# A change to a kernel

A Trainium2 kernel in raw Bass. Each change is traced through the code before it is run; then its result is given, and at the end why.

## The inputs

From the reference program:

~~~python
D_MODEL = 1024
BATCH = 1
SEQ = 256
DEPTH = 1
DEC_BATCH = 1
DEC_SEQ = 512
PAST_LEN = 128
D_REC = 512
N_REC_HEADS = 8
REC_HEAD = D_REC // N_REC_HEADS
CONV_W = 4
CONV_LEFT = 2
LRU_C = 8.0
D_SGU = 512
N_SGU_HEADS = 8
SGU_HEAD = D_SGU // N_SGU_HEADS
CHUNK = 128
D_MIX = D_REC + D_SGU
D_IN = 2 * D_REC + 2 * D_SGU
N_GROUPS = 4
N_EXP_PER_GROUP = 4
N_EXPERTS = N_GROUPS * N_EXP_PER_GROUP
TOP_K = 2
D_EXPERT = 512
D_PLE = 256
EPS = 1e-6
kernel_name = "hymba_style_rglru_sgu_hiermoe_encoder"
~~~

The reference program's inputs, by name, type and shape:

~~~text
x_prompt: float32 [1, 256, 1024]
x_sample: float32 [1, 512, 1024]
p_prompt: float32 [1, 1, 256, 256]
p_sample: float32 [1, 1, 512, 256]
g_mix: float32 [1, 1024]
w_in: float32 [1, 1024, 2048]
conv_w: float32 [1, 4, 512]
conv_b: float32 [1, 512]
lru_w_a: float32 [1, 2, 8, 64, 64]
lru_b_a: float32 [1, 2, 512]
lru_w_x: float32 [1, 2, 8, 64, 64]
lru_b_x: float32 [1, 2, 512]
lru_lambda: float32 [1, 2, 512]
sgu_ln_g: float32 [1, 512]
sgu_ln_b: float32 [1, 512]
sgu_w_s: float32 [1, 8, 128, 128]
sgu_b_s: float32 [1, 8, 128]
g_rec_out: float32 [1, 512]
g_sgu_out: float32 [1, 512]
w_out: float32 [1, 1024, 1024]
g_ffn: float32 [1, 1024]
w_router_group: float32 [1, 1024, 4]
b_router_group: float32 [1, 4]
w_router_expert: float32 [1, 1024, 16]
b_router_expert: float32 [1, 16]
w_exp_gate: float32 [1, 16, 1024, 512]
w_exp_up: float32 [1, 16, 1024, 512]
w_exp_down: float32 [1, 16, 512, 1024]
g_ple: float32 [1, 1024]
w_ple_gate: float32 [1, 1024, 1024]
w_ple_proj: float32 [1, 256, 1024]
g_final: float32 [1024]
~~~

## The kernel

This version passes the check below. Parts that the changes do not touch are left out, as marked.

~~~python
from contextlib import ExitStack
# ... lines 2 to 7 stand in the diff
ACT = mybir.ActivationFunctionType
AX = mybir.AxisListType
P = 128
D = 1024
KD = D // P
NPROMPT, NSAMPLE = 256, 512
NTOK = NPROMPT + NSAMPLE
NT = NTOK // P
SEGS = [(0, NPROMPT), (NPROMPT, NSAMPLE)]
DR = 512
C4 = DR // P
NH = 8
HD = DR // NH
NG, NEG = 4, 4
NE = NG * NEG
# ... lines 23 to 28 left out
MAX_OVER = 2 * NTOK // CAP
# ... lines 30 to 34 left out
CONV_W, CONV_B, B_A, B_X, LAM, G_REC, G_SGU, B_S = 0, 16, 20, 28, 36, 44, 48, 52
NPAR = 60
def hybrid_encoder_kernel(nc, x_prompt, x_sample, p_prompt, p_sample, g_mix, w_in, conv_w, conv_b, lru_w_a,
                          lru_b_a, lru_w_x, lru_b_x, lru_lambda, sgu_ln_g, sgu_ln_b, sgu_w_s, sgu_b_s,
                          g_rec_out, g_sgu_out, w_out, g_ffn, w_router_group, b_router_group,
                          w_router_expert, b_router_expert, w_exp_gate, w_exp_up, w_exp_down, g_ple,
                          w_ple_gate, w_ple_proj, g_final, y_prompt, y_sample):
    n2_dram = nc.dram_tensor("n2_scratch", (NTOK, D), F32, kind="Internal").ap()
    y_dram = nc.dram_tensor("y_scratch", (NSLOT, D), F32, kind="Internal").ap()
    def token_rows(prompt, sample, i):
        src, at = (prompt, i) if i < 2 else (sample, i - 2)
        return src[at * P:(at + 1) * P, :]
    with ExitStack() as ctx:
        def sb(name, shape, dt=F32):
# ... lines 49 to 60 stand in the diff
        early = ring[:, 5, :]
        wbd = early[:, 0:2048]
        w_s = early[:, 2048:3072].rearrange("p (h s) -> p h s", h=NH)
# ... lines 64 to 70 stand in the diff
        gr = regN[:, 0:C4 * NTOK].rearrange("p (c t) -> p c t", c=C4)
        TR, TI, A0, TT, HF = (regR[:, j * NTOK:(j + 1) * NTOK] for j in range(5))
        xc = regX[:, :].rearrange("p (c t) -> p c t", c=C4)
        ident = sb("ident", [P, P])
        zeros = sb("zeros", [P, 512])
        ones = sb("ones", [P, 2])
        gB = sb("gB", [P, D])
        par_rows = regR[0:NPAR, 0:P]
        chan = sb("chan", [P, NPAR])
        wr = sb("wr", [P, KD, NG + NE])
        br = sb("br", [P, NG + NE])
        tri = sb("tri", [P, P], BF16)
        onesb = sb("onesb", [P, P], BF16)
        tokid = sb("tokid", [P, NT, 2], BF16)
        iota = sb("iota", [P, CAP])
        iota16 = sb("iota16", [P, NE])
        iota4 = sb("iota4", [P, 4])
        small = sb("small", [P, 400])
        rankm = sb("rankm", [P, NE + 2, NT])
        table = sb("table", [P, 64], I32)
        slots = sb("slots", [P, 2, NT], I32)
        idsi = sb("idsi", [P, 2, 2], I32)
        idsf = sb("idsf", [P, 2, 2])
# ... lines 94 to 97 left out
        def tiny(n):
            at = taken[0]
# ... lines 100 to 105 left out
        at = 0
# ... lines 107 to 120 left out
        gF = regR[:, 2048:2048 + D]
        pp_sb = [ring[:, 0, n * 512:(n + 1) * 512] if n < 8 else ring[:, 3, (n - 4) * 512:(n - 3) * 512] for n in range(2 * NT)]
        silu = regR[:, 0:F4 * CAP].rearrange("p (f s) -> p f s", f=F4)
        hid = regR[:, F4 * CAP:2 * F4 * CAP].rearrange("p (f s) -> p f s", f=F4)
        bank = [ctx.enter_context(nc.psum_tensor(f"bank{b}", [P, 512], F32)) for b in range(8)]
        x_in = [sem(f"x_in{i}") for i in range(NT)]
        ring_in = [sem(f"ring_in{s}") for s in range(6)]
# ... lines 128 to 130 left out
        filled = sem("filled")
# ... lines 132 to 140 left out
        us_sq, us_rstd, us_scaled = sem("us_sq"), sem("us_rstd"), sem("us_scaled")
        rec_y, rec_sq, rec_g = sem("rec_y"), sem("rec_sq"), sem("rec_g")
# ... lines 143 to 148 stand in the diff
        last_over = sem("last_over")
        onehot_ready, ids_full, ids_ready = sem("onehot_ready"), sem("ids_full"), sem("ids_ready")
# ... lines 151 to 158 left out
        p_in = sem("p_in")
        moe_added = sem("moe_added")
# ... lines 161 to 167 stand in the diff
        fillers = [[f"v{2 * j + a}" for a in range(2)] for j in range(3)]
        fillers += [[f"u{2 * j + a}" for a in range(2)] for j in range(3)]
        fillers += [[f"mix{hh}" for hh in range(NH)], [f"gr{c}{s}" for c in range(C4) for s in range(2)]]
# ... lines 171 to 183 stand in the diff
                groups += [(f"n2T{i - 1}{j}", "act" if j else "dve") for j in range(2)]
            if i >= 2:
                groups += [(f"route{i - 2}", "dve")]
        groups += [("rank", "dve")]
        number = {name: n for n, (name, _) in enumerate(groups)}
        drain_count, seen = {}, {"act": 0, "dve": 0}
        for name, who in groups:
            seen[who] += 1
            drain_count[name] = seen[who]
        NGROUP = len(groups)
# ... lines 194 to 201 left out
        for n, (name, who) in enumerate(late):
# ... lines 203 to 207 left out
        def ps(name):
            return bank[number[name] % 8]
        def wait_full(eng, name):
            eng.wait_ge(filled, number[name] + 1)
        def wait_drained(eng, name):
            eng.wait_ge(act_drained if drainer[name] == "act" else dve_drained, drain_count[name])
        def wait_bank(pe, name):
            n = number[name]
            if n >= 8 and not NGROUP <= n < NGROUP + 8:
                wait_drained(pe, allgroups[n - 8][0])
        class Chain:
            def __init__(self, eng, s):
                self.eng, self.sem, self.n = eng, s, 0
            def link(self, ins):
                self.n += 1
                ins.then_inc(self.sem, 1)
                self.eng.wait_ge(self.sem, self.n)
        ssum, rstd = tiny(6 * 3), tiny(6 * 3)
        fsum, frstd = tiny(6), tiny(6)
        bn, mv, lvar, lrstd = tiny(6 * NT), tiny(2 * NT), tiny(NT), tiny(NT)
        usum, urstd, rsum, rrstd = tiny(NT), tiny(NT), tiny(NT), tiny(NT)
        hb = tiny(16)
        nlam, lab, lexp, lden, ls, ls2, lpoly, sp = (tiny(8) for _ in range(8))
# ... lines 231 to 234 left out
        def tiny(n):
            at = taken[0] - first
            taken[0] += n
            assert at + n <= 5 * NTOK - 2900
            return regR[:, 2900 + at:2900 + at + n]
        logit = tiny(NT * 20).rearrange("p (i n) -> p i n", i=NT)
        gmax, gidx, gsum, gtop = tiny(NT), tiny(NT), tiny(NT), tiny(NT)
        gsh, gexp, gone = (tiny(NT * 4).rearrange("p (i n) -> p i n", i=NT) for _ in range(3))
        el, el2, one1, one2, cand = (tiny(NT * 4).rearrange("p (i n) -> p i n", i=NT) for _ in range(5))
        e16 = tiny(NT * NE).rearrange("p (i g e) -> p i g e", i=NT, g=NG)
        m1, m2, i1, i2, xe, den = (tiny(NT) for _ in range(6))
        work = [regR[:, j * 160:j * 160 + NT * NE] for j in range(10)]
        oh1, oh2, chose, prefix, rank, slotm, lt = (w.rearrange("p (i e) -> p i e", i=NT) for w in work[:7])
        pick = work[7].rearrange("p (i e) -> p i e", i=NT)
        choseb = sb("choseb", [P, NT * NE], BF16)
        nexp, over, incl, excl, base = (tiny(NE) for _ in range(5))
        oq = regR[:, 1600:1600 + 4 * NE].rearrange("p (q e) -> p q e", q=4)
        ojn = regR[:, 1700:1700 + MAX_OVER * NE].rearrange("p (j e) -> p j e", j=MAX_OVER)
        oj2 = regR[:, 1900:1900 + MAX_OVER * NE].rearrange("p (j e) -> p j e", j=MAX_OVER)
        jexp, jfirst, jcnt = (tiny(MAX_OVER) for _ in range(3))
        T_NUM, T_EXP, T_COUNT = 0, 1, 16
        def yg(n):
            b = n % NYG
# ... lines 258 to 263 stand in the diff
            for i in range(NT):
                sp.dma_start(h[:, i, :], token_rows(x_prompt, x_sample, i)).then_inc(x_in[i], 16)
                if i == 0:
                    sp.dma_start(gB[:], g_mix[0].partition_broadcast(P)).then_inc(gB_in, 16)
            def load_in(s, col):
                sp.dma_start(slot3(s), w_in[:, col:col + DR].rearrange("(k p) n -> p k n", p=P)).then_inc(ring_in[s], 16)
            rows = lambda w, pat, **kw: w.rearrange(pat, **kw)
            for at_row, src in ((CONV_W, rows(conv_w, "k (c p) -> (k c) p", p=P)), (CONV_B, rows(conv_b, "o (c p) -> (o c) p", p=P)),
                                (B_A, rows(lru_b_a, "d (c p) -> (d c) p", p=P)), (B_X, rows(lru_b_x, "d (c p) -> (d c) p", p=P)),
                                (LAM, rows(lru_lambda, "d (c p) -> (d c) p", p=P)), (G_REC, rows(g_rec_out, "o (c p) -> (o c) p", p=P)),
                                (G_SGU, rows(g_sgu_out, "o (c p) -> (o c) p", p=P)), (B_S, sgu_b_s)):
                sp.dma_start(par_rows[at_row:at_row + src.shape[0], :], src).then_inc(par_in, 16)
            load_in(0, 0)
            sp.wait_ge(consts, 1)
            for g, src in enumerate((lru_w_a, lru_w_x)):
                for d in range(2):
                    for half in range(2):
                        lo = half * HD
# ... lines 282 to 299 stand in the diff
            for j in range(2):
                cols = slice(j * 512, (j + 1) * 512)
                sp.dma_start(more_rows[0:whole * P, cols].rearrange("(a p) d -> p a d", p=P),
                             zeros[:, :].unsqueeze(1).to_broadcast([P, whole, 512])).then_inc(zeroed, 16)
                sp.dma_start(more_rows[whole * P:, cols], zeros[0:MAX_OVER * CAP - whole * P, :]).then_inc(zeroed, 16)
            sp.wait_ge(v_ready, NT)
# ... lines 306 to 311 stand in the diff
                w = src[bass.ds(e, 1), :, :].rearrange("a r n -> (a r) n")
                dst = ring[:, s, :].rearrange("p (k n) -> p k n", k=F4) if src is w_exp_down else slot3(s)
                sp.dma_start(dst, w.rearrange("(k p) n -> p k n", p=P)).then_inc(ring_in[s], 16)
            def load_expert(par, e, waits):
# ... lines 316 to 325 stand in the diff
                    gu, down = [(gu_full, 2 * done)], [(yhi_full, done), (thi_full, done)]
                    load_expert(par, 2 * i + par, (gu, gu, down))
            sp.wait_ge(routed, 1)
            more = sp.value_load(table[0:1, T_NUM:T_NUM + 1], min_val=0, max_val=MAX_OVER)
            with sp.If(more > 0):
                with sp.Fori(0, more) as j:
                    e = sp.value_load(table[0:1, bass.ds(j + T_EXP, 1)], min_val=0, max_val=NE - 1)
                    gu, down = [(gu_full, 2 * (NE + j))], [(yhi_full, NE + j), (thi_full, NE + j)]
                    load_expert(0, e, (gu, gu, down))
# ... lines 335 to 338 left out
            for a, s in enumerate((1, 2)):
                sp.dma_start(slot3(s), w_ple_gate[:, a * 512:(a + 1) * 512].rearrange("(k p) n -> p k n", p=P)).then_inc(ring_in[s], 16)
            sp.wait_ge(yhi_full, NE - 1)
            sp.wait_ge(thi_full, NE - 1)
            sp.dma_start(ring[:, 3, 0:2 * D].rearrange("p (k n) -> p k n", k=2),
                         w_ple_proj.rearrange("(k p) n -> p k n", p=P)).then_inc(ring_in[3], 16)
            for i in range(NT):
                sp.wait_ge(fin_norm, i + 1)
                sp.dma_start(token_rows(y_prompt, y_sample, i), ntok[:, i, :]).then_inc(stored, 16)
            sp.wait_ge(stored, 16 * NT)
        @block.gpsimd
        def _(pool):
# ... lines 351 to 359 left out
            nc.gpsimd.memset(ones[:], 1.0).then_inc(consts, 1)
# ... lines 361 to 377 left out
            def rstd_of(src, dst, n, scale, out_sem):
                ch.link(nc.gpsimd.tensor_scalar(src, src, scale, EPS, ALU.mult, ALU.add))
                nc.gpsimd.tensor_tensor(dst, src, nhalf[:, 0:n], ALU.pow).then_inc(out_sem, 1)
            def norm_rstd(k, tiles=range(NT)):
                for i in tiles:
                    pool.wait_ge(sumsq_done, k * NT + i + 1)
# ... lines 384 to 395 stand in the diff
            pool.wait_ge(n2_stored, 16 * NT)
            def gather(r, par, ids_at):
# ... lines 398 to 430 left out
            for i in range(NT + 1):
                if NT - NYG // 2 + 1 <= i + 2 < NT:
                    norm_rstd(2, [i + 2])
                if i >= 1:
                    pool.wait_ge(fin_sumsq, i)
                    rstd_of(fsum[:, i - 1:i], frstd[:, i - 1:i], 1, 1.0 / D, fin_rstd)
        @block.tensor
        def _(pe):
            pe.wait_ge(consts, 16)
            def transposes(name, parts):
                wait_bank(pe, name)
                at = 0
                for src, n in parts:
                    q = nc.tensor.transpose(ps(name)[:src.shape[1], at:at + n], src, ident[0:n, 0:n])
                    at += n
                q.then_inc(filled, 1)
            def product(name, out, pairs):
                wait_bank(pe, name)
# ... lines 449 to 454 stand in the diff
                    for j in range(2):
                        transposes(f"{prefix}{i}{j}", [(ntok[:, i, (4 * j + a) * P:(4 * j + a + 1) * P], P) for a in range(4)])
            norm_transposes("nT", 0)
            pe.wait_ge(par_in, 16 * 8)
            transposes("par", [(par_rows[:, :], NPAR)])
# ... lines 460 to 478 stand in the diff
                        pe.wait_ge(v_ready, NT)
                        wait_drained(pe, "wsT1")
# ... lines 481 to 490 stand in the diff
                if unit == 0:
                    pe.wait_ge(wbd_in, 16 * 8)
                for g in range(2):
                    w = wbd[:, ((d * 2 + g) * C4 + c) * P:((d * 2 + g) * C4 + c + 1) * P]
                    for s, (t0, n) in enumerate(SEGS):
                        name = f"gate{unit}{g}{s}"
                        product(name, ps(name)[:, 0:n], [(w, xc[:, c, t0:t0 + n])])
                for name in fillers[unit]:
                    filler(name)
            for c in range(C4):
                for s, tiles in enumerate(((0, 1, 2, 3), (4, 5))):
                    if c == 0:
# ... lines 503 to 533 stand in the diff
                        for s, tiles in enumerate(((0, 1, 2, 3), (4, 5))):
                            transposes(f"pT{k}{s}", [(p_tm[:, t, k * P:(k + 1) * P], P) for t in tiles])
                if 1 <= i <= NT:
                    norm_transposes("n2T", 1, [i - 1])
                if i >= 2:
# ... lines 539 to 545 stand in the diff
                out = ps("rank")[:, i * NE:(i + 1) * NE]
                parts = [(onesb, t) for t in range(i)] + ([(tri, i)] if i < NT else [])
                for n, (w, t) in enumerate(parts):
                    q = nc.tensor.matmul(out, w[:], choseb[:, t * NE:(t + 1) * NE], start=(n == 0), stop=(n == len(parts) - 1))
            q.then_inc(filled, 1)
            wait_drained(pe, "rank")
            wait_drained(pe, f"n2T{NT - 1}1")
            def ids(at):
                pe.wait_ge(onehot_ready, at + 1)
                if not (isinstance(at, int) and at == 0):
                    pe.wait_ge(ids_ready, 2 * at)
# ... lines 557 to 561 left out
            def turn(part, par, t_at):
# ... lines 563 to 565 left out
                for a in range(4 if part < 2 else KD):
# ... lines 567 to 572 left out
            def hidden(f, par, n):
                sg, su, _ = moe_slots(par)
# ... lines 575 to 595 left out
            def one_round(r, par, loads, prev_hidden, turn_next):
# ... lines 597 to 599 left out
                pe.wait_ge(ring_in[sg], loads[0])
                pe.wait_ge(ring_in[su], loads[1])
# ... lines 602 to 616 left out
                pe.wait_ge(ring_in[sd], loads[2])
# ... lines 618 to 670 left out
            pe.wait_ge(ring_in[3], 16 * (1 + NE // 2 + more + 1))
# ... lines 672 to 677 left out
            for sl in (1, 2):
                pe.wait_ge(ring_in[sl], 16 * (1 + NE // 2 + more + 1))
            for i in range(NT + 1):
# ... lines 681 to 684 left out
                if i >= 1:
                    for j in range(2):
                        wait_drained(pe, f"n3T{i - 1}{j}")
                    for j in range(2):
                        name = f"pg{i - 1}{j}"
                        product(name, ps(name)[:, :], [(nT[:, k, (i - 1) * P:i * P], slot3((1, 2)[j])[:, k, :]) for k in range(KD)])
        @block.scalar
        def _(act):
# ... lines 693 to 696 left out
            def drain(name, out, func=ACT.Identity, view=None, **kw):
                wait_full(act, name)
                nc.scalar.activation(out, ps(name)[:, 0:out.free_size()] if view is None else view, func, **kw).then_inc(act_drained, 1)
            def drain_norm(prefix, tiles=range(NT)):
                for i in tiles:
                    name = f"{prefix}{i}1"
# ... lines 703 to 716 stand in the diff
                elif name[0] == "u":
                    drain(name, u_tm[:, int(name[1]), :], ACT.Gelu_apprx_tanh)
                elif name[:2] == "gr":
                    t0, n = SEGS[int(name[3])]
                    wait_full(act, "mix7")
                    drain(name, gr[:, int(name[2]), t0:t0 + n], ACT.Gelu_apprx_tanh)
            for unit in range(8):
                c, d = unit // 2, unit % 2
                col = d * C4 + c
                if unit == 0:
                    act.wait_ge(decay_ready, 1)
                else:
                    act.wait_ge(scan_part, 2 * unit)
                    if unit >= 2:
                        act.wait_ge(rec_sum, unit // 2)
                for g, dst in enumerate((TR, TI)):
                    for s, (t0, n) in enumerate(SEGS):
                        drain(f"gate{unit}{g}{s}", dst[:, t0:t0 + n], ACT.Tanh, scale=0.5, bias=hb[:, g * 8 + col:g * 8 + col + 1])
                act.wait_ge(act_drained, drain_count[f"gate{unit}01"])
                nc.scalar.activation(A0, TR, ACT.Exp, scale=c4[:, col:col + 1], bias=c4[:, col:col + 1]).then_inc(rec_exp, 1)
                nc.scalar.activation(TT, TR, ACT.Tanh, scale=c2[:, col:col + 1], bias=c2[:, col:col + 1]).then_inc(rec_exp, 1)
# ... lines 738 to 743 stand in the diff
                    fill(name)
                if unit < 7:
                    root()
                if unit == 6:
                    for i in range(NT):
# ... lines 749 to 759 stand in the diff
                    sumsq(i, ssum[:, NT + i:NT + i + 1], dve_drained, drain_count[f"out{i}1r"])
                if i == NT:
                    for k in range(2):
                        drain(f"pT{k}1", pT[:, k, 512:768])
# ... lines 764 to 770 stand in the diff
            nc.scalar.activation(xe, m2, ACT.Exp).then_inc(route_exp, 1)
            def turned(part, par, t_at):
                act.wait_ge(t_full, 3 * t_at + part + 1)
                if part < 2:
                    nc.scalar.activation(moe["xT", par][:, 4 * part:4 * part + 4, 0:P],
                                         bank[4][:, :].rearrange("p (k s) -> p k s", k=4), ACT.Copy).then_inc(t_drained, 1)
                else:
                    nc.scalar.activation(moe["xT", par][:, :, P:CAP],
                                         bank[4][:, 0:KD * CAP2].rearrange("p (k s) -> p k s", k=KD), ACT.Copy).then_inc(t_drained, 1)
# ... lines 780 to 785 left out
            def y_out(r, par, first, store_count):
# ... lines 787 to 789 left out
                nc.scalar.activation(moe["y", par][:, 512:D], bank[7][:, :], ACT.Copy).then_inc(yhi_drained, 1)
                act.wait_ge(thi_full, r + 1)
                nc.scalar.activation(moe["y2", par][:, 512:D], bank[5][0:CAP2, :], ACT.Copy).then_inc(yhi_drained, 1)
# ... lines 793 to 819 left out
            def take_embed(i):
                for j in range(2):
                    drain(f"pp{i}{j}", pp_sb[2 * i + j])
# ... lines 823 to 827 left out
            for i in range(-2, NT + 1):
                if 0 <= i < NT:
                    drain_norm("n3T", [i])
# ... lines 831 to 834 left out
                if i < 1:
                    continue
                for j in range(2):
# ... lines 838 to 842 left out
                    nc.scalar.activation(sig[:, n % 2, :], ps(name)[:, :], ACT.Sigmoid).then_inc(act_drained, 1)
                sumsq(i - 1, fsum[:, i - 1:i], h_ready, 2 * i, fin_sumsq)
        @block.vector
        def _(dve):
# ... lines 847 to 849 left out
            def drain(name, make):
                wait_full(dve, name)
                make(ps(name)).then_inc(dve_drained, 1)
            def normalise(k, i, gain_loads, src, scale):
                dve.wait_ge(rstd_done, k * NT + i + 1)
                dve.wait_ge(gB_in, 16 * gain_loads)
                V.scalar_tensor_tensor(out=ntok[:, i, :], in0=h[:, i, :], scalar=scale[:, src:src + 1], in1=gB[:],
                                       op0=ALU.mult, op1=ALU.mult).then_inc(norm_done, 1)
# ... lines 858 to 868 stand in the diff
            V.tensor_tensor(lab, chan[:, LAM:LAM + 8], nlam, ALU.max).then_inc(halves_ready, 1)
            link(V.tensor_scalar(hb, chan[:, B_A:B_A + 16], 0.5, None, ALU.mult))
            for c in range(C4):
# ... lines 872 to 885 left out
                for s, (t0, n) in enumerate(SEGS):
                    name = f"xr{c}{s}"
                    wait_full(dve, name)
                    x = ps(name)
                    tap = lambda k: chan[:, CONV_W + k * C4 + c:CONV_W + k * C4 + c + 1]
# ... lines 891 to 896 left out
            def fill(name):
# ... lines 898 to 908 left out
                elif name[:3] == "mix":
                    hh = int(name[3])
                    if hh == 0:
                        dve.wait_ge(act_drained, drain_count["u5"])
                    uu = u_tm[:, :, hh * HD:(hh + 1) * HD]
                    drain(name, lambda b: V.scalar_tensor_tensor(out=uu, in0=b[:, 0:NT * HD].rearrange("p (i c) -> p i c", i=NT),
                                                                 scalar=chan[:, B_S + hh:B_S + hh + 1], in1=uu, op0=ALU.add, op1=ALU.mult))
            for unit in range(8):
                c, d = unit // 2, unit % 2
                dve.wait_ge(act_drained, drain_count[f"gate{unit}11"])
                link(V.scalar_tensor_tensor(out=TI, in0=TI, scalar=1.0, in1=xc[:, c, :], op0=ALU.add, op1=ALU.mult))
                dve.wait_ge(rec_exp, 2 * (unit + 1))
# ... lines 921 to 923 left out
                for name in fillers[unit]:
                    fill(name)
                dve.wait_ge(rec_mult, unit + 1)
                link(V.tensor_tensor(TI, TI, TR, ALU.mult))
                for s, (t0, n) in enumerate(SEGS):
                    if d == 0:
                        q = V.tensor_tensor_scan(HF[:, t0:t0 + n], A0[:, t0:t0 + n], TI[:, t0:t0 + n], 0.0, ALU.mult, ALU.add)
                    else:
                        rev = slice(t0 + n - 1, t0 - 1 if t0 else None, -1)
                        q = V.tensor_tensor_scan(TT[:, rev], A0[:, rev], TI[:, rev], 0.0, ALU.mult, ALU.add)
                    q.then_inc(scan_part, 1)
                dve.wait_ge(scan_part, 2 * (unit + 1))
                if d == 1:
                    V.tensor_tensor(xc[:, c, :], HF, TT, ALU.add).then_inc(rec_sum, 1)
                if unit == 6:
                    dve.wait_ge(us_rstd, 1)
# ... lines 940 to 954 stand in the diff
                if g == "r":
                    drain(name, lambda b: V.scalar_tensor_tensor(out=hs, in0=b[:, :], scalar=rrstd[:, i:i + 1], in1=hs, op0=ALU.mult, op1=ALU.add))
# ... lines 957 to 984 stand in the diff
            idx4 = iota[:, 0:4].unsqueeze(1).to_broadcast([P, NT, 4])
            idxm = iota4[:, :].unsqueeze(1).to_broadcast([P, NT, 4])
# ... lines 987 to 993 left out
            first_max(logit[:, :, 0:NG], gmax, gidx, gone)
            link(V.tensor_tensor(gsh, logit[:, :, 0:NG], b3(gmax), ALU.subtract))
            link(V.tensor_tensor(e16, logit[:, :, NG:].rearrange("p i (g e) -> p i g e", g=NG),
                                 gone.unsqueeze(3).to_broadcast([P, NT, NG, NEG]), ALU.mult))
# ... lines 998 to 1001 left out
            V.tensor_tensor(m2, m2, m1, ALU.subtract).then_inc(route_max, 1)
            dve.wait_ge(route_max, 1)
            for oh, one in ((oh1, one1), (oh2, one2)):
                o4 = oh.rearrange("p i (g e) -> p i g e", g=NG)
                link(V.tensor_copy(o4, gone.unsqueeze(3).to_broadcast([P, NT, NG, NEG])))
# ... lines 1007 to 1013 left out
            def make_onehot(at, e, ramp):
                if not (isinstance(at, int) and at == 0):
                    dve.wait_ge(ids_full, at)
# ... lines 1017 to 1019 left out
            def take_ids(at, par, gathered_before):
                dve.wait_ge(ids_full, at + 1)
# ... lines 1022 to 1025 left out
                dve.wait_ge(ids_sum, 2 * at + 2)
# ... lines 1027 to 1030 left out
            V.tensor_copy(nexp, ps("rank")[:, NT * NE:(NT + 1) * NE]).then_inc(dve_drained, 1)
# ... lines 1032 to 1123 left out
            for i in range(-2, NT + 1):
                if 0 <= i < NT:
                    drain_norm("n3T", [i])
# ... lines 1127 to 1170 left out
        args.append(nc.dram_tensor(name, (n, D), F32, kind="ExternalOutput").ap())
# ... lines 1172 to 1174 left out
~~~

## The check

Each version is built for the chip and then run in the instruction-level simulator with its race detector on. The run must end, and the outputs must be finite and agree with the reference within bounds. A version can fail by a data race, a semaphore race, a deadlock, NaN or inf, wrong values, a read of memory that it has not written, or a refusal by the build. The simulator fills memory that was never written with NaN and refuses most reads of bytes that still belong to an earlier tile.

## Change 1, to the kernel above

~~~diff
--- before.py
+++ after.py
@@ -2,6 +2,7 @@
 import concourse.bass as bass
 from concourse import mybir
 F32 = mybir.dt.float32
+F32R = mybir.dt.float32r
 BF16 = mybir.dt.bfloat16
 I32 = mybir.dt.int32
 ALU = mybir.AluOpType
@@ -49,12 +50,18 @@
             return ctx.enter_context(nc.sbuf_tensor(name, shape, dt))
         def sem(name):
             return ctx.enter_context(nc.semaphore(name))
-        ring = sb("ring", [P, 6, 4096])
-        h = sb("h", [P, NT, D])
-        regT = sb("regT", [P, KD * NTOK])
-        regN = sb("regN", [P, NT * D])
-        regR = sb("regR", [P, 5 * NTOK])
-        regX = sb("regX", [P, C4 * NTOK])
+        big_at = [(nc.sbuf_usable_end - 4 * (6 * 4096 + 3 * NT * D + 5 * NTOK + C4 * NTOK)) // 32 * 32]
+        def region(name, shape):
+            at = big_at[0]
+            big_at[0] += 4 * shape[1] * (shape[2] if len(shape) > 2 else 1)
+            return (nc.alloc_sbuf_tensor_at(name, shape, F32, offset=at),
+                    nc.alloc_sbuf_tensor_at(name + "_r", shape, F32R, offset=at))
+        ring, ringR = region("ring", [P, 6, 4096])
+        h, hR = region("h", [P, NT, D])
+        regT, regTR = region("regT", [P, KD * NTOK])
+        regN, _ = region("regN", [P, NT * D])
+        regR, _ = region("regR", [P, 5 * NTOK])
+        regX, regXR = region("regX", [P, C4 * NTOK])
         wsT = sb("wsT", [P, NH, P])
         def slot3(s):
             return ring[:, s, :].rearrange("p (k n) -> p k n", k=KD)
@@ -64,7 +71,17 @@
         ln_g = early[:, 3072:3584]
         ln_b = early[:, 3584:4096]
         nT = regT[:, :].rearrange("p (k t) -> p k t", k=KD)
-        ysT = ring[:, 1, 0:C4 * NTOK].rearrange("p (c t) -> p c t", c=C4)
+        nT_hi = regTR[:, :].rearrange("p (i k t) -> p k i t", i=NT, k=KD)
+        nT_lo = hR[:, :, :].rearrange("p i (k t) -> p k i t", k=KD)
+        ys_hi = regTR[:, 0:C4 * NTOK].rearrange("p (c t) -> p c t", c=C4)
+        ys_lo = regTR[:, C4 * NTOK:2 * C4 * NTOK].rearrange("p (c t) -> p c t", c=C4)
+        xc_hi = ringR[:, 2, 0:C4 * NTOK].rearrange("p (c t) -> p c t", c=C4)
+        xc_lo = regXR[:, :].rearrange("p (c t) -> p c t", c=C4)
+        xc_hi_f = ring[:, 2, 0:C4 * NTOK].rearrange("p (c t) -> p c t", c=C4)
+        ys_hi_f = regT[:, 0:C4 * NTOK].rearrange("p (c t) -> p c t", c=C4)
+        nT_hi_f = regT[:, :].rearrange("p (i k t) -> p k i t", i=NT, k=KD)
+        SPLIT = {"xr": (0, 1), "v": (2, 3), "u": (4, 0), "gr": (1, 2), "wo0": (3, 4), "wo1": (0, 1)}
+        n2T_buf = regR[:, 0:2 * D].rearrange("p (b k t) -> p b k t", b=2, k=KD)
         ntok = regN[:, :].rearrange("p (i d) -> p i d", i=NT)
         v_tm = regN[:, 0:NT * DR].rearrange("p (i d) -> p i d", i=NT)
         u_tm = regN[:, NT * DR:2 * NT * DR].rearrange("p (i d) -> p i d", i=NT)
@@ -143,6 +160,9 @@
         rr_rstd = sem("rr_rstd")
         h_ready = sem("h_ready")
         n2_stored = sem("n2_stored")
+        hi_ready = {u: sem(f"hi_ready_{u}") for u in SPLIT}
+        lo_ready = {u: sem(f"lo_ready_{u}") for u in SPLIT}
+        nT_high, ys_high, rec_high = sem("nT_high"), sem("ys_high"), sem("rec_high")
         route_max, route_exp, chosen, routed = sem("route_max"), sem("route_exp"), sem("chosen"), sem("routed")
         ids_sum, ramp_ready = sem("ids_sum"), sem("ramp_ready")
         turn_go, gather_go = sem("turn_go"), sem("gather_go")
@@ -161,7 +181,7 @@
         gF_in, pgm_done = sem("gF_in"), sem("pgm_done")
         fin_sumsq, fin_rstd, fin_norm = sem("fin_sumsq"), sem("fin_rstd"), sem("fin_norm")
         stored = sem("stored")
-        groups = [(f"nT{i}{j}", "act" if j else "dve") for i in range(NT) for j in range(2)]
+        groups = [(f"nT{i}{j}", "dve") for i in range(NT) for j in range(2)]
         groups += [("par", "dve")]
         groups += [(f"xr{c}{s}", "dve") for c in range(C4) for s in range(2)]
         groups += [(f"wsT{j}", "act") for j in range(2)]
@@ -171,13 +191,14 @@
         for unit in range(8):
             groups += [(f"gate{unit}{g}{s}", "act") for g in range(2) for s in range(2)]
             groups += [(x, "dve" if x[:3] == "mix" else "act") for x in fillers[unit]]
-        groups += [(f"ysT{c}{s}", "act" if s else "dve") for c in range(C4) for s in range(2)]
-        groups += [(f"out{i}{j}s", "dve") for i in range(2) for j in range(2)]
-        groups += [("ssq", "dve")]
+        groups += [(f"ysT{c}{s}", "dve") for c in range(C4) for s in range(2)]
+        first_half = [("s", i) for i in range(4)] + [("ssq", 0)] + [("r", i) for i in range(4)]
+        first_half += [(g, i) for i in range(4, NT) for g in "sr"]
+        groups += [("ssq" if g == "ssq" else f"out{i}0{g}", "dve") for g, i in first_half]
         pT_groups = [(f"pT{k}{s}", "act" if s else "dve") for k in range(2) for s in range(2)]
         for i in range(NT + 2):
             if i < NT:
-                groups += [(f"out{i}{j}{g}", "dve") for j in range(2) for g in ("r" if i < 2 else "sr")]
+                groups += [(f"out{i}1{g}", "dve") for g in "sr"]
             if i == NT:
                 groups += pT_groups
             if 1 <= i <= NT:
@@ -258,6 +279,21 @@
             return ring[:, 4 + b // 4, (b % 4) * D:(b % 4 + 1) * D]
         def moe_slots(par):
             return (1, 2, 3) if par == 0 else (4, 5, 0)
+        QW = 1024
+        def split_high(act, unit):
+            lo, hi = SPLIT[unit]
+            act.wait_ge(ring_in[lo], 32 if unit == "wo1" else 16)
+            for q in range(4):
+                c = slice(q * QW, (q + 1) * QW)
+                nc.scalar.activation(ringR[:, hi, c], ring[:, lo, c], ACT.Copy).then_inc(hi_ready[unit], 1)
+        def split_low(eng, engine, unit):
+            lo, hi = SPLIT[unit]
+            for q in range(4):
+                c = slice(q * QW, (q + 1) * QW)
+                eng.wait_ge(hi_ready[unit], q + 1)
+                engine.tensor_tensor(ringR[:, lo, c], ring[:, lo, c], ring[:, hi, c], ALU.subtract).then_inc(lo_ready[unit], 1)
+        def both_parts(unit):
+            return tuple(ringR[:, s, :].rearrange("p (k n) -> p k n", k=KD) for s in reversed(SPLIT[unit]))
         block = ctx.enter_context(nc.Block())
         @block.sync
         def _(sp):
@@ -282,18 +318,16 @@
                         dst = wbd[lo:lo + HD, (d * 2 + g) * C4 * P:(d * 2 + g + 1) * C4 * P].rearrange("i (c j) -> i c j", c=C4)[:, :, lo:lo + HD]
                         sp.dma_start(dst, src[d].rearrange("(c s) i j -> s i c j", s=2)[half]).then_inc(wbd_in, 16)
             sp.dma_start(w_s, sgu_w_s.rearrange("h t s -> t h s")).then_inc(ws_in, 16)
-            load_in(1, 3 * DR)
+            load_in(2, 3 * DR)
             sp.dma_start(ln_g, sgu_ln_g[0].partition_broadcast(P)).then_inc(ln_in, 16)
             sp.dma_start(ln_b, sgu_ln_b[0].partition_broadcast(P)).then_inc(ln_in, 16)
-            load_in(2, 2 * DR)
-            load_in(3, DR)
+            load_in(4, 2 * DR)
             sp.dma_start(wr[:, :, 0:NG], w_router_group.rearrange("(k p) n -> p k n", p=P)).then_inc(wr_in, 16)
             sp.dma_start(wr[:, :, NG:], w_router_expert.rearrange("(k p) n -> p k n", p=P)).then_inc(wr_in, 16)
             sp.dma_start(br[:, 0:NG], b_router_group[0].partition_broadcast(P)).then_inc(wr_in, 16)
             sp.dma_start(br[:, NG:], b_router_expert[0].partition_broadcast(P)).then_inc(wr_in, 16)
-            sp.dma_start(slot3(4), w_out[:, 0:512].rearrange("(k p) n -> p k n", p=P)).then_inc(ring_in[4], 16)
             wait_full(sp, f"xr{C4 - 1}1")
-            sp.dma_start(slot3(0), w_out[:, 512:1024].rearrange("(k p) n -> p k n", p=P)).then_inc(ring_in[0], 16)
+            load_in(1, DR)
             sp.wait_ge(consts, 16)
             more_rows = y_dram[NE * CAP:, :]
             whole = MAX_OVER * CAP // P
@@ -306,6 +340,12 @@
             wait_drained(sp, "wsT1")
             for i in range(NT):
                 sp.dma_start(p_tm[:, i, :], token_rows(p_prompt, p_sample, i)).then_inc(p_in, 16)
+            for j, (s, last) in enumerate(((3, "v5"), (0, "u5"))):
+                wait_full(sp, last)
+                sp.dma_start(slot3(s), w_out[:, j * 512:(j + 1) * 512].rearrange("(k p) n -> p k n", p=P)).then_inc(ring_in[s], 16)
+            wait_full(sp, f"gr{C4 - 1}1")
+            for i in range(NT):
+                sp.dma_start(h[:, i, :], token_rows(x_prompt, x_sample, i)).then_inc(x_in[i], 16)
             def load_weights(s, src, e, waits):
                 for sm, value in waits:
                     sp.wait_ge(sm, value)
@@ -316,10 +356,12 @@
                 for s, src, wait in zip(moe_slots(par), (w_exp_gate, w_exp_up, w_exp_down), waits):
                     load_weights(s, src, e, wait)
             full = lambda name: (filled, number[name] + 1)
-            load_weights(2, w_exp_up, 0, [full("u5")])
-            load_weights(3, w_exp_down, 0, [full("gr31")])
+            load_weights(3, w_exp_down, 0, [full(f"out{NT - 1}0r")])
+            load_weights(4, w_exp_gate, 1, [])
             load_weights(1, w_exp_gate, 0, [full(f"out{NT - 1}1r")])
-            load_expert(1, 1, ([], [full("pT11")], []))
+            load_weights(2, w_exp_up, 0, [])
+            load_weights(5, w_exp_up, 1, [full("pT11")])
+            load_weights(0, w_exp_down, 1, [])
             with sp.Fori(1, NE // 2) as i:
                 for par in range(2):
                     done = 2 * i + par - 1
@@ -384,12 +426,16 @@
                     a = k * NT + i
                     rstd_of(ssum[:, a:a + 1], rstd[:, a:a + 1], 1, 1.0 / D, rstd_done)
             norm_rstd(0)
+            split_low(pool, nc.gpsimd, "v")
+            split_low(pool, nc.gpsimd, "u")
             for i in range(NT):
                 pool.wait_ge(ln_var, i + 1)
                 ch.link(nc.gpsimd.tensor_scalar(lvar[:, i:i + 1], mv[:, 2 * i + 1:2 * i + 2], 1.0, EPS, ALU.mult, ALU.add))
                 nc.gpsimd.tensor_tensor(lrstd[:, i:i + 1], lvar[:, i:i + 1], nhalf[:, 0:1], ALU.pow).then_inc(ln_rstd, 1)
+            split_low(pool, nc.gpsimd, "gr")
             pool.wait_ge(us_sq, NT)
             rstd_of(usum, urstd, NT, 1.0 / DR, us_rstd)
+            split_low(pool, nc.gpsimd, "wo0")
             wait_drained(pool, "ssq")
             rstd_of(rsum, rrstd, NT, 1.0 / DR, rr_rstd)
             norm_rstd(1)
@@ -449,6 +495,16 @@
                 for k, (a, b) in enumerate(pairs):
                     q = nc.tensor.matmul(out, a, b, start=(k == 0), stop=(k == len(pairs) - 1))
                 q.then_inc(filled, 1)
+            def product3(name, out, terms):
+                wait_bank(pe, name)
+                passes = [(a[i], b[j]) for a, b in terms for i, j in ((0, 0), (0, 1), (1, 0))]
+                for n, (a, b) in enumerate(passes):
+                    q = nc.tensor.matmul(out, a, b, start=(n == 0), stop=(n == len(passes) - 1))
+                q.then_inc(filled, 1)
+            def n_cols(k, i0, n):
+                return nT_hi[:, k, i0:i0 + n, :], nT_lo[:, k, i0:i0 + n, :]
+            def n_tile(k, i):
+                return nT_hi[:, k, i, :], nT_lo[:, k, i, :]
             def norm_transposes(prefix, k, tiles=range(NT)):
                 for i in tiles:
                     pe.wait_ge(norm_done, k * NT + i + 1)
@@ -460,19 +516,23 @@
             for i in range(NT):
                 for j in range(2):
                     wait_drained(pe, f"nT{i}{j}")
-            pe.wait_ge(ring_in[0], 16)
+            pe.wait_ge(lo_ready["xr"], 4)
+            def channel_major(unit, c, s):
+                t0, n = SEGS[s]
+                name = f"{unit}{c}{s}"
+                w = both_parts(unit)
+                product3(name, ps(name)[:, 0:n], [([x[:, k, c * P:(c + 1) * P] for x in w], n_cols(k, t0 // P, n // P)) for k in range(KD)])
             for c in range(C4):
-                for s, (t0, n) in enumerate(SEGS):
-                    name = f"xr{c}{s}"
-                    product(name, ps(name)[:, 0:n], [(slot3(0)[:, k, c * P:(c + 1) * P], nT[:, k, t0:t0 + n]) for k in range(KD)])
+                for s in range(2):
+                    channel_major("xr", c, s)
             pe.wait_ge(ws_in, 16)
             for j in range(2):
                 transposes(f"wsT{j}", [(w_s[:, 4 * j + a, :], P) for a in range(4)])
             def filler(name):
                 if name[0] in "vu":
-                    i, s = int(name[1]), 1 if name[0] == "v" else 2
-                    pe.wait_ge(ring_in[s], 16)
-                    product(name, ps(name)[:, :], [(nT[:, k, i * P:(i + 1) * P], slot3(s)[:, k, :]) for k in range(KD)])
+                    i, w = int(name[1]), both_parts(name[0])
+                    pe.wait_ge(lo_ready[name[0]], 4)
+                    product3(name, ps(name)[:, :], [(n_tile(k, i), [x[:, k, :] for x in w]) for k in range(KD)])
                 elif name[:3] == "mix":
                     hh = int(name[3])
                     if hh == 0:
@@ -481,10 +541,8 @@
                     product(name, ps(name)[:, 0:NT * HD].rearrange("p (i c) -> p i c", i=NT),
                             [(wsT[:, hh, :], v_tm[:, :, hh * HD:(hh + 1) * HD])])
                 else:
-                    c, s = int(name[2]), int(name[3])
-                    t0, n = SEGS[s]
-                    pe.wait_ge(ring_in[3], 16)
-                    product(name, ps(name)[:, 0:n], [(slot3(3)[:, k, c * P:(c + 1) * P], nT[:, k, t0:t0 + n]) for k in range(KD)])
+                    pe.wait_ge(lo_ready["gr"], 4)
+                    channel_major("gr", int(name[2]), int(name[3]))
             for unit in range(8):
                 c, d = unit // 2, unit % 2
                 wait_drained(pe, f"xr{c}1")
@@ -503,31 +561,32 @@
                         pe.wait_ge(us_scaled, tiles[-1] + 1)
                     transposes(f"ysT{c}{s}", [(u_tm[:, i, c * P:(c + 1) * P], P) for i in tiles])
             def out_product(i, j, g):
-                w, src, row = slot3((4, 0)[j]), (xc if g == "r" else ysT), (0 if g == "r" else C4)
+                w = both_parts(f"wo{j}")
+                src, row = ((xc_hi, xc_lo), 0) if g == "r" else ((ys_hi, ys_lo), C4)
                 name = f"out{i}{j}{g}"
-                product(name, ps(name)[:, :], [(src[:, c, i * P:(i + 1) * P], w[:, row + c, :]) for c in range(C4)])
+                product3(name, ps(name)[:, :], [([x[:, c, i * P:(i + 1) * P] for x in src], [x[:, row + c, :] for x in w]) for c in range(C4)])
             for c in range(C4):
                 for s in range(2):
                     wait_drained(pe, f"ysT{c}{s}")
-            pe.wait_ge(ring_in[4], 16)
-            pe.wait_ge(ring_in[0], 32)
-            for i in range(2):
-                for j in range(2):
-                    out_product(i, j, "s")
-            pe.wait_ge(rec_sq, C4)
-            wait_bank(pe, "ssq")
-            for i in range(NT):
-                for c in range(C4):
-                    q = nc.tensor.matmul(ps("ssq")[:, i:i + 1], gr[:, c, i * P:(i + 1) * P], ones[:, 0:1],
-                                         start=(c == 0), stop=(c == C4 - 1))
-            q.then_inc(filled, 1)
-            pe.wait_ge(rec_g, C4)
+            pe.wait_ge(lo_ready["wo0"], 4)
+            for g, i in first_half:
+                if g != "ssq":
+                    out_product(i, 0, g)
+                    continue
+                pe.wait_ge(rec_sq, C4)
+                wait_bank(pe, "ssq")
+                for t in range(NT):
+                    for c in range(C4):
+                        q = nc.tensor.matmul(ps("ssq")[:, t:t + 1], gr[:, c, t * P:(t + 1) * P], ones[:, 0:1],
+                                             start=(c == 0), stop=(c == C4 - 1))
+                q.then_inc(filled, 1)
+                pe.wait_ge(rec_g, C4)
+            pe.wait_ge(lo_ready["wo1"], 4)
             pe.wait_ge(wr_in, 16 * 4)
             for i in range(NT + 2):
                 if i < NT:
-                    for j in range(2):
-                        for g in ("r" if i < 2 else "sr"):
-                            out_product(i, j, g)
+                    for g in "sr":
+                        out_product(i, 1, g)
                 if i == NT:
                     pe.wait_ge(p_in, 16 * NT)
                     for k in range(2):
@@ -539,7 +598,7 @@
                     for j in range(2):
                         wait_drained(pe, f"n2T{i - 2}{j}")
                     name = f"route{i - 2}"
-                    product(name, ps(name)[:, 0:NG + NE], [(nT[:, k, (i - 2) * P:(i - 1) * P], wr[:, k, :]) for k in range(KD)])
+                    product(name, ps(name)[:, 0:NG + NE], [(n2T_buf[:, i % 2, k, :], wr[:, k, :]) for k in range(KD)])
             pe.wait_ge(chosen, 1)
             wait_bank(pe, "rank")
             for i in range(NT + 1):
@@ -703,14 +762,22 @@
                     drain(name, nT[:, 4:8, i * P:(i + 1) * P], view=ps(name)[:, :].rearrange("p (k t) -> p k t", k=4))
             for i in range(NT):
                 sumsq(i, ssum[:, i:i + 1], x_in[i], 16)
-            drain_norm("nT")
+            for i in range(NT):
+                for j in range(2):
+                    name = f"nT{i}{j}"
+                    wait_full(act, name)
+                    nc.scalar.activation(nT_hi[:, 4 * j:4 * j + 4, i, :], ps(name)[:, :].rearrange("p (k t) -> p k t", k=4),
+                                         ACT.Copy).then_inc(nT_high, 1)
+            split_high(act, "xr")
             act.wait_ge(halves_ready, 1)
             nc.scalar.activation(lexp, lab, ACT.Exp, scale=-1.0).then_inc(exp_lam, 1)
             act.wait_ge(norm_done, NT)
             act.dma_start(gB[:], g_ffn[0].partition_broadcast(P)).then_inc(gB_in, 16)
+            split_high(act, "v")
             for j in range(2):
                 name = f"wsT{j}"
                 drain(name, wsT[:, 4 * j:4 * j + 4, :], view=ps(name)[:, :].rearrange("p (h t) -> p h t", h=4))
+            split_high(act, "u")
             def fill(name):
                 if name[0] == "v":
                     drain(name, v_tm[:, int(name[1]), :], ACT.Gelu_apprx_tanh)
@@ -738,6 +805,8 @@
                 def root():
                     act.wait_ge(rec_m2, unit + 1)
                     nc.scalar.activation(TR, TR, ACT.Sqrt, scale=0.25).then_inc(rec_mult, 1)
+                if unit == 3:
+                    split_high(act, "gr")
                 if unit == 7:
                     root()
                 for name in fillers[unit]:
@@ -749,11 +818,19 @@
                         act.wait_ge(dve_drained, drain_count["mix7"])
                         nc.scalar.activation(v_tm[:, i, :], u_tm[:, i, :], ACT.Square, accum_out=usum[:, i:i + 1]).then_inc(us_sq, 1)
                         act.wait_ge(us_sq, i + 1)
+                    split_high(act, "wo0")
             for c in range(C4):
-                drain(f"ysT{c}1", ysT[:, c, 512:768], scale=chan[:, G_SGU + c:G_SGU + c + 1])
+                for s, (t0, n) in enumerate(((0, 512), (512, 256))):
+                    name = f"ysT{c}{s}"
+                    wait_full(act, name)
+                    nc.scalar.activation(ys_hi[:, c, t0:t0 + n], ps(name)[:, 0:n], ACT.Copy,
+                                         scale=chan[:, G_SGU + c:G_SGU + c + 1]).then_inc(ys_high, 1)
             for c in range(C4):
                 act.wait_ge(rec_y, c + 1)
                 nc.scalar.activation(gr[:, c, :], xc[:, c, :], ACT.Square).then_inc(rec_sq, 1)
+            for c in range(C4):
+                nc.scalar.activation(xc_hi[:, c, :], xc[:, c, :], ACT.Copy, scale=chan[:, G_REC + c:G_REC + c + 1]).then_inc(rec_high, 1)
+            split_high(act, "wo1")
             wait_full(act, "ssq")
             for i in range(NT + 1):
                 if i < NT:
@@ -764,7 +841,8 @@
                 if i >= 1:
                     act.wait_ge(norm_done, NT + i)
                     act.dma_start(n2_dram[(i - 1) * P:i * P, :], ntok[:, i - 1, :]).then_inc(n2_stored, 16)
-                    drain_norm("n2T", [i - 1])
+                    name = f"n2T{i - 1}1"
+                    drain(name, n2T_buf[:, (i - 1) % 2, 4:8, :], view=ps(name)[:, :].rearrange("p (k t) -> p k t", k=4))
             act.dma_start(gB[:], g_ple[0].partition_broadcast(P)).then_inc(gB_in, 16)
             act.wait_ge(route_max, 1)
             nc.scalar.activation(gexp, gsh, ACT.Exp).then_inc(route_exp, 1)
@@ -858,11 +936,17 @@
             def drain_norm(prefix, tiles=range(NT)):
                 for i in tiles:
                     drain(f"{prefix}{i}0", lambda b, i=i: V.tensor_copy(nT[:, 0:4, i * P:(i + 1) * P], b[:, :].rearrange("p (k t) -> p k t", k=4)))
+            def low_nT(i):
+                for j in range(2):
+                    dve.wait_ge(nT_high, 2 * i + j + 1)
+                    drain(f"nT{i}{j}", lambda b: V.tensor_tensor(nT_lo[:, 4 * j:4 * j + 4, i, :], b[:, :].rearrange("p (k t) -> p k t", k=4),
+                                                                 nT_hi_f[:, 4 * j:4 * j + 4, i, :], ALU.subtract))
             for i in range(NT):
                 normalise(0, i, 1, i, rstd)
                 if i:
-                    drain_norm("nT", [i - 1])
-            drain_norm("nT", [NT - 1])
+                    low_nT(i - 1)
+            low_nT(NT - 1)
+            split_low(dve, V, "xr")
             drain("par", lambda b: V.tensor_copy(chan[:, :], b[:, 0:NPAR]))
             dve.wait_ge(dve_drained, drain_count["par"])
             link(V.tensor_scalar(nlam, chan[:, LAM:LAM + 8], -1.0, None, ALU.mult))
@@ -940,15 +1024,18 @@
                     for i in range(NT):
                         V.tensor_scalar(u_tm[:, i, :], u_tm[:, i, :], urstd[:, i:i + 1], None, ALU.mult).then_inc(us_scaled, 1)
             for c in range(C4):
-                drain(f"ysT{c}0", lambda b, c=c: V.tensor_scalar(ysT[:, c, 0:512], b[:, :], chan[:, G_SGU + c:G_SGU + c + 1], None, ALU.mult))
+                for s, (t0, n) in enumerate(((0, 512), (512, 256))):
+                    dve.wait_ge(ys_high, 2 * c + s + 1)
+                    drain(f"ysT{c}{s}", lambda b: V.scalar_tensor_tensor(out=ys_lo[:, c, t0:t0 + n], in0=b[:, 0:n], scalar=chan[:, G_SGU + c:G_SGU + c + 1],
+                                                                         in1=ys_hi_f[:, c, t0:t0 + n], op0=ALU.mult, op1=ALU.subtract))
             for c in range(C4):
                 dve.wait_ge(rec_sum, c + 1)
                 dve.wait_ge(act_drained, drain_count[f"gr{c}1"])
                 V.tensor_tensor(xc[:, c, :], xc[:, c, :], gr[:, c, :], ALU.mult).then_inc(rec_y, 1)
             for c in range(C4):
-                dve.wait_ge(rec_sq, c + 1)
-                dve.wait_ge(rec_y, c + 1)
-                V.tensor_scalar(xc[:, c, :], xc[:, c, :], chan[:, G_REC + c:G_REC + c + 1], None, ALU.mult).then_inc(rec_g, 1)
+                dve.wait_ge(rec_high, c + 1)
+                V.scalar_tensor_tensor(out=xc_lo[:, c, :], in0=xc[:, c, :], scalar=chan[:, G_REC + c:G_REC + c + 1],
+                                       in1=xc_hi_f[:, c, :], op0=ALU.mult, op1=ALU.subtract).then_inc(rec_g, 1)
             def add_out(i, j, g):
                 hs = h[:, i, j * 512:(j + 1) * 512]
                 name = f"out{i}{j}{g}"
@@ -957,28 +1044,34 @@
                 else:
                     drain(name, lambda b: V.tensor_tensor(hs, b[:, :], hs, ALU.add))
                 dve.wait_ge(dve_drained, drain_count[name])
-            for i in range(2):
-                for j in range(2):
-                    add_out(i, j, "s")
-            drain("ssq", lambda b: V.tensor_copy(rsum, b[:, 0:NT]))
-            dve.wait_ge(rr_rstd, 1)
+            for n, (g, i) in enumerate(first_half):
+                if g == "ssq":
+                    drain("ssq", lambda b: V.tensor_copy(rsum, b[:, 0:NT]))
+                    dve.wait_ge(rr_rstd, 1)
+                    continue
+                if n < 4 or i >= 4:
+                    dve.wait_ge(x_in[i], 32)
+                add_out(i, 0, g)
+                if n == 8:
+                    split_low(dve, V, "wo1")
             dve.wait_ge(wr_in, 64)
+            def take_n2T(i):
+                drain(f"n2T{i}0", lambda b: V.tensor_copy(n2T_buf[:, i % 2, 0:4, :], b[:, :].rearrange("p (k t) -> p k t", k=4)))
             def take_logits(i):
                 drain(f"route{i}", lambda b: V.tensor_tensor(logit[:, i, :], b[:, 0:NG + NE], br[:, :], ALU.add))
             for i in range(NT):
-                for j in range(2):
-                    for g in ("r" if i < 2 else "sr"):
-                        add_out(i, j, g)
-                    if j == 0 and i >= 1:
-                        normalise(1, i - 1, 2, NT + i - 1, rstd)
+                add_out(i, 1, "s")
                 if i >= 1:
-                    drain_norm("n2T", [i - 1])
+                    normalise(1, i - 1, 2, NT + i - 1, rstd)
+                add_out(i, 1, "r")
+                if i >= 1:
+                    take_n2T(i - 1)
                 if i >= 2:
                     take_logits(i - 2)
             for k in range(2):
                 drain(f"pT{k}0", lambda b, k=k: V.tensor_copy(pT[:, k, 0:512], b[:, :]))
             normalise(1, NT - 1, 2, 2 * NT - 1, rstd)
-            drain_norm("n2T", [NT - 1])
+            take_n2T(NT - 1)
             take_logits(NT - 2)
             take_logits(NT - 1)
             b3 = lambda a: a.unsqueeze(2).to_broadcast([P, NT, 4])
~~~

### Trace

1. Hunks in order.
- `F32R` is added.
- The six big regions are placed by hand at the top of SBUF, each with an F32 name and an F32R alias on the same bytes.
- New views: `nT_hi` (regT), `nT_lo` (h), `ys_hi/lo` (regT), `xc_hi` (ring 2), `xc_lo` (regX), `n2T_buf` (regR[0:2048]); `SPLIT` gives (lo, hi) ring slots.
- New semaphores: `hi_ready`, `lo_ready`, `nT_high`, `ys_high`, `rec_high`.
- `groups`: nT and ysT are drained by dve; the out groups are reordered through `first_half`.
- `split_high`, `split_low`, `both_parts` are added.
- SP: v goes to slot 2, u to 4, gr to 1, w_out to 3 and 0; `h` is reloaded; expert loads are reordered.
- Pool: three `split_low` calls for v, u, gr and one for wo0.
- PE: `product3` replaces the xr, v, u, gr and out products; route reads `n2T_buf`.
- ACT: high parts of nT, ys, xc and five weight units; the n2T drain moves.
- DVE: low parts, reordered `add_out`, `take_n2T`.

2. Space. The regions hold 24576+18432+3840+3072 = 49920 floats, 199680 bytes, as before. The total with the small tensors cannot be formed from the printed lines.

3. xr (lo 0, hi 1). ACT waits `ring_in[0]` 16 and writes slot 1; DVE waits `hi_ready`; PE waits `lo_ready["xr"]` 4. SP overwrites slot 1 only after `wait_full(sp, "xr31")`. That chain holds.

4. v (2, 3). The slots are fresh, Pool follows `hi_ready["v"]`, and slot 3 is reloaded after `v5` is full. Ordered.

5. u (4, 0). ACT writes slot 0, which PE read as xr low. Is xr finished? `split_high(act, "u")` follows `drain("wsT1")`, whose `wait_full` counts a group issued after all xr matmuls, and the Trainium skill, "PSUM — Partial Sum Buffer", states that matmuls complete in program order. The drain's wait closes it.

6. gr (1, 2). Slot 1 gets one DMA before this point, so `ring_in[1]` 16 is the right count. ACT writes slot 2 (v low) at unit 3, after the gate drains of unit 3, which come after `v5` on PE. Pool's gr split waits behind `ln_var` for six tiles, all produced by unit 2; PE needs `lo_ready["gr"]` at unit 7. No cycle.

7. `nT_lo` lives in `h`. DVE writes tile i after `normalise(0, i)` and after `nT_high`, which follows PE, `norm_done` and `sumsq`. The reload waits for `gr31`, the last reader, and `add_out` waits `x_in[i]` 32 at n = 0..3 (i = 0..3) and for i = 4, 5. Sound.

8. wo0 (3, 4). The wait is `act.wait_ge(ring_in[lo], 32 if unit == "wo1" else 16)`. Increments on `ring_in[3]`: `load_in(3, DR)` is removed, v-high is written by ACT, so the w_out DMA is the first, giving 16. Slot 4 (u low) is overwritten at unit 6, after `u5`. For wo1, `ring_in[0]` has xr (16) and w_out (32); slot 1 (gr low) is overwritten after the `ysT` waits. Both counts match.

9. Can the w_out DMAs be issued in time? SP passes `v_ready`, `wsT1`, then `v5` and `u5` full, all before unit 6. The DMA into slot 0 follows `u5`, PE's last read of u high; Pool's read of it precedes `lo_ready["u"]`. No cycle and no overlap.

10. Later ring counts. Slot 1: gr plus experts plus `w_ple_gate`, matching the printed `16 * (1 + NE // 2 + more + 1)`; slot 2: one early load; slot 3: one; slot 4: one (u); slot 0: two. These equal the old counts. Expert DMAs: slot 3 and 4 after `out50r`, slots 1, 2 and 0 after `out51r`, the last readers of wo1 and `xc_hi`. Does the second DMA on `ring_in[3]` confuse ACT's wait for 16? It follows `out50r`, which needs `lo_ready["wo0"]`, so the wait has passed.

11. PSUM banks read by ACT and then DVE. `low_nT` waits `nT_high` 2i+j+1, and the ysT drain waits `ys_high` 2c+s+1, so the two reads are serial and `dve_drained` frees the bank. Deadlock check for nT: ACT runs six `sumsq`, then waits on PE; `nT40` (n = 8) waits for `nT00` drained, which DVE issues after `normalise(1)`. Progress holds. For ysT: regT is overwritten after `gr31`, since the ysT groups follow it on PE.

12. `xc_hi` on ACT. The copy reads `xc[:, c]` after the loop that waited `rec_y` up to 4. It writes slot 2 (gr high), last read by `gr31`. DVE's `xc_lo` write overwrites `xc[:, c]`, which ACT's Square also reads, and the wait `rec_sq` is removed. What remains is `dve.wait_ge(rec_high, c + 1)`, incremented by a later ACT instruction. The same skill page states that the ScalarE queue is strict FIFO and that engine-attached updates fire on completion, so the Square precedes that increment. DVE's own `rec_y` write is ordered through ACT's wait. PE reads after `rec_g` 4, placed before the first r product.

13. DVE order in `first_half`: n = 0..3 s, 4 ssq, 5..8 r, then 40s, 40r, 50s, 50r. The names match `groups`. `split_low(dve, V, "wo1")` at n = 8 waits `hi_ready["wo1"]`, which ACT issues after `rec_high` with no dependence on later DVE work. PE runs at most eight groups ahead. In the second loop DVE drains out s, out r, n2T(i-1)0, route(i-2), the order of `groups`; after the loop it is pT, n2T50, route4, route5, also matching. `normalise(1, i-1)` needs `sumsq` after `out(i-1)1r`, already drained.

14. `n2T_buf` double buffer. Tile t sits in buffer t % 2; route(i-2) reads `i % 2`, the same parity. Tile t+2 is drained after `n2T(t+2)` is full, at trip t+3, and route t runs at trip t+2, earlier on PE. Overlap in regR: TR, TI, A0 are dead after unit 7, ordered through `rec_sum` and `rec_y`; `logit` starts at 2900. `oh1` and the other `work` views at regR[0:] are written after `take_logits(5)`, which waits route5 full. Clean.

15. Operand legality. The F32R outputs come from ACT, DVE and Pool into SBUF, with no DMA into an F32R name, so no casting DMA on SP. Moving size is at most 512 columns. Each matmul operand is read under the F32R name it was written under; the `_f` views and `ring[:, hi, c]` read bytes written under the other alias. How the simulator treats such aliased names, and whether Copy accepts a pointer scale, the Trainium skill does not say. Numerically hi·hi + hi·lo + lo·hi drops only lo·lo.

16. Weighing. No step leads to a certain fault. The open risks are alias handling (a refused read) and the builder's view of the Copy with `scale=chan[...]`; neither is shown by printed lines. The riskiest new access is the in-place `xc_lo` write against ACT's Square, closed by `dve.wait_ge(rec_high, c + 1)`. The forecast is a pass.

Verdict before the run: it passes the check (chance of passing: 62 in 100).

### Result

The version read memory that it had not written, or went out of bounds.

~~~text
RuntimeError: Attempt to read data for sbuf tensor regT_53 (id: 10) accessed memory that's potentially conflicting with
  - regT_r_54 (line 58, 
~~~

## Trying a fix

The message says that a read through regT_53 touched bytes conflicting with regT_r_54; line 58 stands in its entry for regT_r_54, and the message is cut there. ACT writes the high part through `nT_hi`, a view of `regTR`. DVE then waits on `nT_high` and `low_nT` reads the same bytes through `nT_hi_f`, a view of `regT`. The order is right, but the name is not the one that last wrote. Earlier reads of `h` went through the name its DMA wrote, and evidently passed despite the alias. The change set this off with its `_f` views. A repair must read each high part under its F32R name. The same slip stands in `ys_hi_f`, `xc_hi_f` and `ring[:, hi, c]` of `split_low`. Changing the readers keeps the matmul operands written as F32R.

~~~diff
--- before.py
+++ after.py
@@ -78,7 +78,4 @@
         xc_hi = ringR[:, 2, 0:C4 * NTOK].rearrange("p (c t) -> p c t", c=C4)
         xc_lo = regXR[:, :].rearrange("p (c t) -> p c t", c=C4)
-        xc_hi_f = ring[:, 2, 0:C4 * NTOK].rearrange("p (c t) -> p c t", c=C4)
-        ys_hi_f = regT[:, 0:C4 * NTOK].rearrange("p (c t) -> p c t", c=C4)
-        nT_hi_f = regT[:, :].rearrange("p (i k t) -> p k i t", i=NT, k=KD)
         SPLIT = {"xr": (0, 1), "v": (2, 3), "u": (4, 0), "gr": (1, 2), "wo0": (3, 4), "wo1": (0, 1)}
         n2T_buf = regR[:, 0:2 * D].rearrange("p (b k t) -> p b k t", b=2, k=KD)
@@ -292,5 +289,5 @@
                 c = slice(q * QW, (q + 1) * QW)
                 eng.wait_ge(hi_ready[unit], q + 1)
-                engine.tensor_tensor(ringR[:, lo, c], ring[:, lo, c], ring[:, hi, c], ALU.subtract).then_inc(lo_ready[unit], 1)
+                engine.tensor_tensor(ringR[:, lo, c], ring[:, lo, c], ringR[:, hi, c], ALU.subtract).then_inc(lo_ready[unit], 1)
         def both_parts(unit):
             return tuple(ringR[:, s, :].rearrange("p (k n) -> p k n", k=KD) for s in reversed(SPLIT[unit]))
@@ -941,5 +938,5 @@
                     dve.wait_ge(nT_high, 2 * i + j + 1)
                     drain(f"nT{i}{j}", lambda b: V.tensor_tensor(nT_lo[:, 4 * j:4 * j + 4, i, :], b[:, :].rearrange("p (k t) -> p k t", k=4),
-                                                                 nT_hi_f[:, 4 * j:4 * j + 4, i, :], ALU.subtract))
+                                                                 nT_hi[:, 4 * j:4 * j + 4, i, :], ALU.subtract))
             for i in range(NT):
                 normalise(0, i, 1, i, rstd)
@@ -1028,5 +1025,5 @@
                     dve.wait_ge(ys_high, 2 * c + s + 1)
                     drain(f"ysT{c}{s}", lambda b: V.scalar_tensor_tensor(out=ys_lo[:, c, t0:t0 + n], in0=b[:, 0:n], scalar=chan[:, G_SGU + c:G_SGU + c + 1],
-                                                                         in1=ys_hi_f[:, c, t0:t0 + n], op0=ALU.mult, op1=ALU.subtract))
+                                                                         in1=ys_hi[:, c, t0:t0 + n], op0=ALU.mult, op1=ALU.subtract))
             for c in range(C4):
                 dve.wait_ge(rec_sum, c + 1)
@@ -1036,5 +1033,5 @@
                 dve.wait_ge(rec_high, c + 1)
                 V.scalar_tensor_tensor(out=xc_lo[:, c, :], in0=xc[:, c, :], scalar=chan[:, G_REC + c:G_REC + c + 1],
-                                       in1=xc_hi_f[:, c, :], op0=ALU.mult, op1=ALU.subtract).then_inc(rec_g, 1)
+                                       in1=xc_hi[:, c, :], op0=ALU.mult, op1=ALU.subtract).then_inc(rec_g, 1)
             def add_out(i, j, g):
                 hs = h[:, i, j * 512:(j + 1) * 512]
~~~

Every printed read of a high part now uses the name that wrote it, and the low inputs are still read under the name that their DMA or VectorE wrote. Bytes, semaphores and counts are unchanged. The new risk is an F32R input beside an F32 one in a VectorE or Pool subtraction. Left-out readers of the reused regions, or an ordering fault hidden behind the early stop, could still show. A pass is more likely than not. Chance of passing: 72 in 100.

The patched version passed the check.

The run confirms that reading the high parts under their F32R names ends the refusal; the patched version was not run on a chip. Bytes, waits and counts are as before, so by the code the program does the same and only the check is quiet. No split or overlap is given up. The forecast's "name that their DMA or VectorE wrote" misses the low inputs of nT and ysT, which are PSUM banks written by TensorE. No run tested the four reads separately.

## Why change 1 failed

The rule comes from the message and the check: for most reads, bytes are readable only under the tensor that last wrote them, whatever the semaphores order. The passing kernel had one tensor per region, so no such pair existed. By the code, only the checker objects: both names share `offset=at`, and `dve.wait_ge(nT_high, 2 * i + j + 1)` orders the read after the write. Neither version was run on a chip.

The trace in hindsight. Step 15 saw the place and let it go: "the `_f` views and `ring[:, hi, c]` read bytes written under the other alias." It left the treatment of such names open, although the check as printed refuses most reads of bytes that still belong to an earlier tile. Step 16 then claimed that "neither is shown by printed lines", which is false for the alias risk, and its opening "No step leads to a certain fault" is false for the same reason. `region` prints two `alloc_sbuf_tensor_at` calls at one offset, and no printed line writes `regT` under that name before `low_nT` reads `nT_hi_f`. No reordering would have avoided the refusal. Step 11 visited `low_nT` but checked only ordering and progress, not the name under which it reads the high part.

Step 1 miscounts: ACT splits six weight units (xr, v, u, gr, wo0, wo1), not five. Step 15 says that each matmul operand is read under an F32R name, which holds only for `product3`: the gate, mix, `ssq` and route matmuls read F32 operands under F32 names. The other risk named, Copy with `scale=chan[...]`, stands unchanged in the patched version, which passed.

To carry over. When a change allocates two tensors at one SBUF offset, check for every read which of the two names last wrote those bytes. Read them through the writer's tensor, since the simulator refuses most reads through the twin even when a semaphore orders them.
